# A change to a kernel

A Trainium2 kernel in Tile for eight cores. Each change is traced through the code before it is run; then its result is given, and at the end why.

## The inputs

From the reference program:

~~~python
D_MODEL = 1024
BATCH = 1
SEQ = 1024
DEPTH = 1
DEC_BATCH = 1
DEC_SEQ = 1024
PAST_LEN = 128
F_WIDTH = D_MODEL
F_GROUPS = 4
F_GROUP_DIM = F_WIDTH // F_GROUPS
H_WIDTH = D_MODEL
H_ORDER = 2
N_DIR = 2
SHORT_CONV = 3
FILT_EMB = 33
FILT_BANDS = (FILT_EMB - 1) // 2
FILT_HIDDEN = 64
N_BRANCH = 2
RMS_EPS = 1e-6
DECAY_TARGET = 1e-2
FAST_DECAY_PCT = 0.3
SLOW_DECAY_PCT = 1.5
PROJ_COLS = 2 * F_WIDTH + (H_ORDER + 1) * H_WIDTH + H_WIDTH + N_BRANCH * D_MODEL
kernel_name = "fourier_hyena_gated_encoder"
_drawn_inputs = setup_float32
def setup_float32(seed: int = 0) -> dict:
    key = jax.random.key(0)
    ks = jax.random.split(key, 20)
    f32 = jnp.float32
    nrm = lambda k, shape, s: jax.random.normal(k, shape, f32) * s
    base_decay = jnp.abs(jnp.linspace(math.log(DECAY_TARGET) / FAST_DECAY_PCT,
                                      math.log(DECAY_TARGET) / SLOW_DECAY_PCT,
                                      H_WIDTH, dtype=f32))
    decay = jnp.broadcast_to(base_decay, (DEPTH, N_DIR, H_ORDER, H_WIDTH))
    decay = decay + nrm(ks[11], (DEPTH, N_DIR, H_ORDER, H_WIDTH), 0.1)
    return {
        "x_prompt": nrm(ks[0], (BATCH, SEQ, D_MODEL), 1.0),
        "x_sample": nrm(ks[1], (DEC_BATCH, DEC_SEQ, D_MODEL), 1.0),
        "g_pre": 1.0 + nrm(ks[2], (DEPTH, D_MODEL), 0.02),
        "w_in": nrm(ks[3], (DEPTH, D_MODEL, PROJ_COLS), D_MODEL ** -0.5),
        "w_short": nrm(ks[4], (DEPTH, SHORT_CONV, 3 * H_WIDTH), SHORT_CONV ** -0.5),
        "filt_w1": nrm(ks[5], (DEPTH, FILT_EMB, FILT_HIDDEN), FILT_EMB ** -0.5),
        "filt_b1": nrm(ks[6], (DEPTH, FILT_HIDDEN), 0.1),
        "filt_freq1": 1.0 + nrm(ks[7], (DEPTH, FILT_HIDDEN), 0.05),
        "filt_w2": nrm(ks[8], (DEPTH, FILT_HIDDEN, FILT_HIDDEN), FILT_HIDDEN ** -0.5),
        "filt_b2": nrm(ks[9], (DEPTH, FILT_HIDDEN), 0.1),
        "filt_freq2": 1.0 + nrm(ks[10], (DEPTH, FILT_HIDDEN), 0.05),
        "filt_w3": nrm(ks[12], (DEPTH, FILT_HIDDEN, N_DIR * H_ORDER * H_WIDTH),
                       FILT_HIDDEN ** -0.5),
        "filt_decay": decay,
        "hyena_d": nrm(ks[13], (DEPTH, H_ORDER, H_WIDTH), 0.1),
        "w_fourier_out": nrm(ks[14], (DEPTH, F_WIDTH, D_MODEL), F_WIDTH ** -0.5),
        "w_hyena_out": nrm(ks[15], (DEPTH, H_WIDTH, D_MODEL), H_WIDTH ** -0.5),
        "b_merge": nrm(ks[16], (DEPTH, N_BRANCH * D_MODEL), 0.01),
        "w_out": nrm(ks[17], (DEPTH, D_MODEL, D_MODEL), D_MODEL ** -0.5),
        "g_post": 1.0 + nrm(ks[18], (DEPTH, D_MODEL), 0.02),
    }
def setup_float32(seed=0):
    import zlib
    import numpy as np
    out = dict(_drawn_inputs(seed))
    spreads = {}
    factors = {'w_short': 4.295,
     'filt_w1': 6.69,
     'filt_b1': 8.0,
     'filt_freq1': 8.0,
     'filt_w2': 6.327,
     'filt_b2': 8.0,
     'filt_freq2': 8.0,
     'filt_w3': 6.168,
     'filt_decay': 8.0,
     'hyena_d': 3.872,
     'w_hyena_out': 4.272,
     'b_merge': 8.0,
     'g_post': 12.266,
     'w_fourier_out': 3.627}
    for name, (base, spread) in spreads.items():
        noise = np.random.default_rng([zlib.crc32(name.encode()), seed]).standard_normal(out[name].shape)
        drawn = base * np.exp(spread * noise) if base else spread * noise
        out[name] = __import__('jax').numpy.asarray(drawn.astype(out[name].dtype))
    for name, factor in factors.items():
        out[name] = (out[name] * factor).astype(out[name].dtype)
    return out
def setup_inputs():
    return {k: jnp.asarray(v).astype(jnp.bfloat16) for k, v in setup_float32(0).items()}
~~~

## The kernel

This version passes the check below.

~~~python
import math
from contextlib import ExitStack
import ml_dtypes
import numpy as np
import concourse.bass as bass
from concourse import mybir
from concourse.kernels.custom_comms.mesh import tile_mesh_alltoall_device
from concourse.libnrt import CoreAddress, get_dma_mask_from_physical
from concourse.replica_groups import logical_to_physical_core_id
BF = mybir.dt.bfloat16
F32 = mybir.dt.float32
U16 = mybir.dt.uint16
ALU = mybir.AluOpType
ACTF = mybir.ActivationFunctionType
GROUPS = [list(range(8))]
NP_BF = ml_dtypes.bfloat16
L = 1024
MAGIC = float(1.5 * 2**23)
def input_shard_spec():
    rows = (None, ("core_a", "core_b", "hbm"), None)
    return {"x_prompt": rows, "x_sample": rows}
def _tiles(a):
    return a.reshape(-1, 128, a.shape[1]).transpose(1, 0, 2).reshape(128, -1)
def _constants():
    w0 = 2 * math.pi / L
    p = np.arange(128)
    n = np.arange(256)
    q = np.arange(256)
    Ce = np.cos(w0 * np.outer(n, 2 * q))
    Co = np.cos(w0 * np.outer(n, 2 * q + 1))
    Se = np.sin(w0 * np.outer(n, 2 * q))
    So = np.sin(w0 * np.outer(n, 2 * q + 1))
    So[0] = np.sin(math.pi * (2 * q + 1) / 2)
    k = np.concatenate([2 * q, 2 * q + 1])
    FC = np.cos(w0 * np.outer(n + 0.5, k))
    FS = np.sin(w0 * np.outer(n + 0.5, k))
    FS[:, 0] = (-1.0) ** n
    w = np.full(512, 1.0 / 512)
    w[0] = 1.0 / 1024
    IC = (FC * w).T
    IS = (FS * w).T
    c = {}
    c["kb"] = np.concatenate([_tiles(m) for m in (Ce, Co, Se, So)], axis=1)
    c["fcs"] = np.concatenate([_tiles(FC), _tiles(FS)], axis=1)
    c["ics"] = np.concatenate([_tiles(IC), _tiles(IS)], axis=1)
    t = np.arange(L)
    ft = []
    for par in range(2):
        ph = 2 * math.pi * (np.outer(n, 2 * q + par) % L) / L
        fc_, fs_ = np.cos(ph) / 32, np.sin(ph) / 32
        fs_[0] = (-1.0) ** q / 32
        ft += [_tiles(fc_), _tiles(fs_)]
    c["ft"] = np.concatenate(ft, axis=1)
    m = np.arange(256)
    four = []
    for half in range(2):
        kk = half * 64 + np.arange(64)
        pd = 2 * math.pi * (np.outer(m, kk) % 256) / 256
        cd = np.concatenate([np.cos(pd) / 16, np.sin(pd) / 16], axis=1)
        if half == 0:
            cd[:, 64] = np.cos(math.pi * m) / 16
        ch = np.concatenate([kk, [128 + 64 * half], 256 - kk[:0:-1]])
        pos = {x: i for i, x in enumerate(ch)}
        pm = np.zeros((128, 128))
        sc, sn = np.zeros((128, 128)), np.zeros((128, 128))
        for i, x in enumerate(ch):
            pm[pos[(256 - x) % 256], i] = 1.0
            if x == 128:
                sc[64, i] = 1.0
                continue
            f = min(x, 256 - x) - 64 * half
            sc[f, i] = 1.0
            if x > 0:
                sn[64 + f, i] = -1.0 if x < 128 else 1.0
        sg = np.where(np.arange(128) < (65 if half == 0 else 64), 1.0, -1.0)[:, None]
        four.append(np.concatenate([_tiles(cd), pm, sc, sn, sg], axis=1))
    c["four"] = np.stack(four)
    misc = np.zeros((128, 134))
    misc[:, 0] = (-1.0) ** p
    misc[:, 1:5] = ((-1.0) ** t[:512] / 32).reshape(4, 128).T
    misc[0, 5] = 1.0 / 32
    misc[:, 6:] = np.eye(128)
    c["misc"] = misc
    c["altrow"] = ((-1.0) ** q).reshape(1, 256)
    out = {key: np.ascontiguousarray(v.astype(NP_BF)) for key, v in c.items()}
    def feat(pos):
        bands = np.linspace(np.float32(1e-4), np.float32(15), 16, dtype=np.float32).astype(np.float64)
        ang = (2.0 * math.pi * pos / L)[:, None] * bands[None]
        z = np.concatenate([(pos / (L - 1))[:, None], np.cos(ang), -np.sin(ang)], axis=1)
        return z.T
    nn = np.concatenate([np.arange(-1, 257), np.arange(511, 769)]).astype(np.float64)
    out["z2"] = np.ascontiguousarray(np.concatenate([feat(nn), feat(1024 - nn)], axis=0).astype(np.float32))
    tt = np.zeros((128, 20), np.float32)
    for i in range(2):
        r = 128 * i + p
        for v, ps in enumerate((r, r - 1, 512 - r, 511 - r, 512 + r, 511 + r, 1024 - r, 1023 - r)):
            tt[:, v * 2 + i] = -ps / (L - 1.0)
    for v, ps in enumerate((256, 255, 768, 767)):
        tt[:, 16 + v] = -ps / (L - 1.0)
    out["tt"] = tt
    return out
def _gather_to_rank0(tc, cc, every, mine, sems):
    n = len(sems)
    w = mine.shape[1] // n
    for arm in tc.SwitchCoreId([mybir.EngineType.Pool], n=256):
        rank = arm.logical % 8
        phys = [logical_to_physical_core_id(arm.logical - rank + i, arm.node_id_4) for i in range(8)]
        masks = [get_dma_mask_from_physical(p, phys[0]) for p in phys]
        dst = CoreAddress.from_physical(phys[0])
        for j, sem in enumerate(sems):
            sl = slice(j * w, j * w + w)
            if rank == 0:
                cc.wait_inc(sem, sum(m.bit_count() for m in masks[1:]), acquire=[every[:, 1:8, sl]])
            else:
                cc.remote_dma(every[:, rank, sl], mine[:, sl], remote_sem=sem, pid=dst.pnc, routing_id=dst.rid, dma_engine_mask=masks[rank])
def kernel(tc, ins, outs):
    nc = tc.nc
    C = {k: nc.inline_tensor(v, name="const_" + k) for k, v in _constants().items()}
    w_in = ins["w_in"][0]
    w_in3 = w_in.rearrange("(k p) c -> p k c", p=128)
    xs = (ins["x_prompt"][0], ins["x_sample"][0])
    V = nc.vector
    TT = nc.vector.tensor_tensor
    with ExitStack() as es:
        P = lambda name, bufs=1: es.enter_context(tc.sbuf_pool(name=name, bufs=bufs))
        one = P("one")
        b16 = P("b16", 2)
        b8 = P("b8", 1)
        b4 = P("b4", 7)
        c4 = P("c4", 6)
        c2 = P("c2", 6)
        f2 = P("f2", 3)
        s2 = P("s2", 8)
        work = P("work", 2)
        ps = es.enter_context(tc.psum_pool(name="ps", bufs=3))
        pf = es.enter_context(tc.psum_pool(name="pf", bufs=3))
        pt = es.enter_context(tc.psum_pool(name="pt", bufs=2))
        def psum():
            return ps.tile([128, 512], F32, name="acc")
        def psumf():
            return pf.tile([128, 512], F32, name="accf")
        def psumt():
            return pt.tile([128, 1024], BF, name="tacc")
        def big(name):
            return b8.tile([128, 4096], BF, name=name, tag="b8")
        def wt(name):
            return b4.tile([128, 8, 256], BF, name=name, tag="b4")
        dma = nc.sync.dma_start
        dma2 = nc.scalar.dma_start
        dma3 = nc.gpsimd.dma_start
        EN = mybir.EngineType
        HEAD = tc.manual_schedule(engines={EN.PE, EN.DVE, EN.Activation, EN.SP})
        HEAD.__enter__()
        ones = one.tile([128, 128], BF, name="ones")
        V.memset(ones[:], 1.0)
        warm = one.tile([1, 2], F32, name="warm")
        V.memset(warm[:], 0.0)
        xown = [f2.tile([128, 1024], BF, name=f"xown{s}", tag="f2") for s in range(2)]
        misc = one.tile([128, 134], BF, name="misc")
        grow = f2.tile([1, 1024], BF, name="grow", tag="mir", bufs=1)
        arow = f2.tile([1, 512], BF, name="arow", tag="fy", bufs=1)
        z2 = c4.tile([66, 516], F32, name="z2", tag="c4")
        w1b = one.tile([66, 128], BF, name="w1b")
        w2b = one.tile([128, 128], BF, name="w2b")
        frow = f2.tile([1, 513], BF, name="frow", tag="fd", bufs=1)[:, 0:512].rearrange("p (i a b) -> p i a b", i=4, a=2)
        w3 = [one.tile([128, 4, 128], BF, name=f"w3{h}") for h in range(2)]
        tt = one.tile([128, 20], F32, name="tt")
        ad = one.tile([128, 4, 128], BF, name="ad")
        ident = misc[:, 6:134]
        onesf = one.tile([128, 128], F32, name="onesf")
        nhalf = one.tile([128, 1], F32, name="nhalf")
        hid = one.tile([128, 643], BF, name="hid")
        V.memset(w1b[:], 0.0)
        V.memset(w2b[:], 0.0)
        V.memset(nhalf[:], -0.5)
        V.memset(onesf[:], 1.0)
        for h in range(2):
            V.memset(w3[h][64 - 64 * h : 128 - 64 * h], 0.0)
        V.memset(hid[:, 516:643], 0.0)
        dma(out=xown[0][:], in_=xs[0])
        dma2(out=misc[:], in_=C["misc"][:, :])
        dma(out=xown[1][:], in_=xs[1])
        nc.scalar.activation(warm[:], warm[:], ACTF.Silu)
        dma2(out=grow[:], in_=ins["g_pre"][0:1, :])
        dma2(out=z2[:], in_=C["z2"][:, :])
        for h in range(2):
            dma2(out=w2b[64 * h : 64 * h + 64, 64 * h : 64 * h + 64], in_=ins["filt_w2"][0])
        for i, nm in enumerate(("filt_freq1", "filt_b1", "filt_b2", "filt_freq2")):
            if i < 2:
                dma3(out=frow[:, i], in_=ins[nm][0:1].unsqueeze(1).to_broadcast([1, 2, 64]))
                dma3(out=w1b[33 * i : 33 * i + 33, 64 * i : 64 * i + 64], in_=ins["filt_w1"][0])
        pid = nc.partition_id()
        half = pid % 2
        wsec = one.tile([128, 5, 8, 128], BF, name="wsec")
        COLS = (2048, 3072, 4096, 5120)
        def load_sec(e):
            dma(out=wsec[:, e], in_=w_in3[:, :, bass.ds(COLS[e] + pid * 128, 128)])
        load_sec(0)
        for i, nm in ((2, "filt_b2"), (3, "filt_freq2")):
            dma(out=frow[:, i], in_=ins[nm][0:1].unsqueeze(1).to_broadcast([1, 2, 64]))
        dcy = ins["filt_decay"][0].rearrange("a b c -> (a b) c")[:, bass.ds(pid * 128, 128)]
        dma(out=arow[:].rearrange("p (f c) -> p f c", f=4), in_=dcy.unsqueeze(0))
        for h in range(2):
            dma(
                out=w3[h][64 * h : 64 * h + 64],
                in_=ins["filt_w3"][0].rearrange("k (f c) -> k f c", c=1024)[:, :, bass.ds(pid * 128, 128)],
            )
        dma(out=tt[:], in_=C["tt"][:, :])
        wsh = one.tile([128, 3, 3], BF, name="wsh")
        def spin(n, acc):
            for i in range(n):
                nc.tensor.matmul(acc[:, 0:128], ones[:], ones[:], start=(i == 0), stop=(i == n - 1))
        spin(20, psumf())
        own = [one.tile([128, 8, 128], BF, name=f"own{s}") for s in range(2)]
        xnT = [b16.tile([128, 8, 8, 128], BF, name=f"xnT{s}", tag="b16") for s in range(2)]
        xg = [c4.tile([128, 8, 128], F32, name=f"xg{s}", tag="c4") for s in range(2)]
        f4 = one.tile([128, 4], F32, name="f4")
        w1f = one.tile([66, 128], F32, name="w1f")
        w2f = one.tile([128, 128], F32, name="w2f")
        ss = [work.tile([128, 1], F32, name="ss") for s in range(2)]
        tps = [psumt() for s in range(2)]
        for s in range(2):
            junk = s2.tile([128, 1024], BF, name="junk", tag="s2")
            nc.scalar.activation(junk[:], xown[s][:], ACTF.Square, scale=1.0 / 32, accum_out=ss[s][:])
            for kk in range(8):
                nc.tensor.transpose(tps[s][:, kk * 128 : kk * 128 + 128], xown[s][:, kk * 128 : kk * 128 + 128], ident)
            if s == 0:
                gacc = psumf()
                for kk in range(8):
                    nc.tensor.matmul(gacc[:, kk : kk + 1], grow[:, kk * 128 : kk * 128 + 128], ones[0:1, 0:1], start=True, stop=True)
                gT = one.tile([128, 8], F32, name="gT")
                V.tensor_scalar(ss[0][:], ss[0][:], 1e-6, None, ALU.add)
                V.tensor_copy(gT[:], gacc[:, 0:8])
        tp3 = [t[:].rearrange("p (k t) -> p k t", k=8) for t in tps]
        nc.scalar.copy(w1f[:], w1b[:])
        for kk in range(8):
            nc.scalar.activation(xg[1][:, kk], tp3[1][:, kk], ACTF.Copy, scale=gT[:, kk : kk + 1])
        def lift(s, h):
            cs = slice(4 * h, 4 * h + 4)
            TT(xg[s][:, cs], tp3[s][:, cs], gT[:, cs].unsqueeze(2).to_broadcast([128, 4, 128]), ALU.mult)
        rstd = [work.tile([128, 1], F32, name="rstd") for s in range(2)]
        diag = [work.tile([128, 128], F32, name="diag") for s in range(2)]
        def power(s):
            if s == 1:
                V.tensor_scalar(ss[s][:], ss[s][:], 1e-6, None, ALU.add)
            nc.gpsimd.tensor_tensor(rstd[s][:], ss[s][:], nhalf[:], ALU.pow)
        def factor(s):
            V.tensor_scalar(diag[s][:], ident, rstd[s][:], None, ALU.mult)
            bc = psumf()
            nc.tensor.matmul(bc[:, 0:128], onesf[:], diag[s][:], start=True, stop=True)
            return bc
        def scale(s, bc, cs):
            return TT(own[s][:, cs], xg[s][:, cs], bc[:, 0:128].unsqueeze(1).to_broadcast([128, cs.stop - cs.start, 128]), ALU.mult)
        h1 = c4.tile([128, 516], F32, name="h1", tag="c4")
        SC = 6.2831850
        def layer(w, x):
            ps_ = [psum() for b in range(2)]
            for b in range(2):
                nc.tensor.matmul(ps_[b][:, :258], w[:], x[:, 258 * b : 258 * b + 258], start=True, stop=True)
            return ps_
        def wave(ps_, f, f0, out):
            us = [c2.tile([128, 258], F32, name="u", tag="c2") for b in range(2)]
            rnd = [c2.tile([128, 258], F32, name="rnd", tag="c2") for b in range(2)]
            for b in range(2):
                V.tensor_scalar(us[b][:], ps_[b][:, :258], f4[:, f : f + 1], f4[:, f0 : f0 + 1], ALU.add, ALU.mult)
            for b in range(2):
                V.tensor_scalar(rnd[b][:], us[b][:], MAGIC, MAGIC, ALU.add, ALU.subtract)
            for b in range(2):
                TT(us[b][:], us[b][:], rnd[b][:], ALU.subtract)
                nc.scalar.activation(out[:, 258 * b : 258 * b + 258], us[b][:], ACTF.Sin, scale=SC)
        power(0)
        lift(0, 0)
        bc0 = factor(0)
        lift(0, 1)
        power(1)
        facc = psumf()
        for i in range(4):
            nc.tensor.matmul(facc[:, i : i + 1], frow[:, i].rearrange("p a b -> p (a b)"), ones[0:1, 0:1], start=True, stop=True)
        scale(0, bc0, slice(0, 4))
        V.tensor_copy(f4[:], facc[:, 0:4])
        V.tensor_scalar(f4[:, 0:4:3], f4[:, 0:4:3], 1.0 / (2 * math.pi), None, ALU.mult)
        l1 = layer(w1f, z2)
        aacc = psum()
        nc.tensor.matmul(aacc[:], ones[0:1, :], arow[:], start=True, stop=True)
        nc.scalar.activation(ad[:].rearrange("p f c -> p (f c)"), aacc[:], ACTF.Abs)
        nc.scalar.copy(w2f[:], w2b[:])
        bc1 = factor(1)
        wave(l1, 1, 0, h1)
        scale(0, bc0, slice(4, 8))
        scale(1, bc1, slice(0, 4))
        V.tensor_copy(wsec[0:1, 1, 0, 0:1], own[1][0:1, 3, 0:1])
        spin(18, pt.tile([128, 512], F32, name="tacc"))
        wave(layer(w2f, h1), 2, 3, hid)
        scale(1, bc1, slice(4, 8))
        for rows, c0 in ((slice(0, 64), 0), (slice(64, 128), 259), (slice(0, 64), 258), (slice(64, 128), 1)):
            V.memset(hid[rows, c0 : c0 + 1], 0.0)
        ttx = one.tile([128, 20], F32, name="ttx")
        V.scalar_tensor_tensor(ttx[:], hid[:, 496:516], 0.0, tt[:], ALU.mult, ALU.add)
        kb = c4.tile([128, 4, 2, 256], BF, name="kb", tag="c4")
        fcs = one.tile([128, 2, 2, 512], BF, name="fcs")
        ics = one.tile([128, 2, 4, 256], BF, name="ics")
        dcol = one.tile([128, 2], BF, name="dcol")
        bm = one.tile([128, 16], BF, name="bm")
        altrow = one.tile([128, 256], BF, name="altrow")
        nc.gpsimd.memset(altrow[:], 0.0)
        for ap in (wsec[0:1, 2, 0, 0:1], wsec[0:1, 3, 0, 0:1], kb[0:1, 0, 0, 0:1], fcs[0:1, 0, 0, 0:1], ics[0:1, 0, 0, 0:1], bm[0:1, 0:1], dcol[0:1, 0:1], altrow[0:1, 0:1], wsh[0:1, 0, 0:1]):
            V.tensor_copy(ap, own[1][0:1, 7, 0:1])
        HEAD.__exit__(None, None, None)
        load_sec(1)
        PARTS = ((0, 0, 4), (0, 4, 8), (1, 0, 8))
        with tc.collective(replica_groups=GROUPS, shared_outs=[xnT[0][:], xnT[1][:]], sems=3) as cc:
            for (s, k0, k1), sem in zip(PARTS, cc.sems):
                cc.remote_dma_broadcast_einops(
                    xnT[s][:].rearrange("p r k t -> p r (k t)")[:, :, k0 * 128 : k1 * 128],
                    own[s][:, k0:k1].rearrange("p k t -> p (k t)"),
                    remote_sem=sem,
                    repeat="R p f -> S p R f",
                )
            for (s, k0, k1), sem in zip(PARTS, cc.sems):
                cc.wait_inc(sem, 16, acquire=[xnT[s][:, :, k0:k1]])
        with nc.allow_non_contiguous_dma(reason="small"):
            dma(out=wsh[:], in_=ins["w_short"][0].rearrange("k (s c) -> c k s", c=1024)[bass.ds(pid * 128, 128)])
            dma(out=dcol[:], in_=ins["hyena_d"][0].rearrange("o c -> c o")[bass.ds(pid * 128, 128)])
        dma(out=kb[:].rearrange("p a b c -> p (a b c)"), in_=C["kb"][:, :])
        dma(out=altrow[0:1], in_=C["altrow"][:, :])
        load_sec(2)
        load_sec(3)
        dma(out=fcs[:].rearrange("p a b c -> p (a b c)"), in_=C["fcs"][:, :])
        dma(out=ics[:].rearrange("p a b c -> p (a b c)"), in_=C["ics"][:, :])
        with nc.allow_non_contiguous_dma(reason="small"):
            dma(out=bm[:], in_=ins["b_merge"][0].rearrange("(k p) -> p k", p=128))
        def inproj(sec, s, hf):
            acc = pre.pop((sec, s, hf), None)
            k0 = 4 if acc else 0
            acc = acc or psumf()
            for kk in range(k0, 8):
                mm_ = nc.tensor.matmul(acc[:], wsec[:, sec, kk], xnT[s][:, 4 * hf : 4 * hf + 4, kk], start=(kk == 0), stop=(kk == 7))
                first_mm.setdefault((sec, s, hf), mm_)
            return acc
        pps, first_mm, pre = {}, {}, {}
        def prefill(sec, hf):
            acc = pre[sec, 0, hf] = psumf()
            for kk in range(4):
                nc.tensor.matmul(acc[:], wsec[:, sec, kk], xnT[0][:, 4 * hf : 4 * hf + 4, kk], start=(kk == 0), stop=False)
        def hv_steps(sec, s, after=None):
            pp = f2.tile([128, 1026], BF, name="pp", tag="pp", bufs=3)
            nc.gpsimd.memset(pp[:, 0:1], 0.0)
            nc.gpsimd.memset(pp[:, 1025:1026], 0.0)
            pps[sec, s] = pp
            for hf in range(2):
                acc = inproj(sec, s, hf)
                with tc.issue_after(after[hf]) if after and after[hf] is not None else ExitStack():
                    (V.tensor_copy if sec < 2 and s == 0 else nc.scalar.copy)(pp[:, 1 + hf * 512 : 513 + hf * 512], acc[:])
                yield
        def hv_in(sec, s):
            for _ in hv_steps(sec, s):
                pass
        def hv(sec, s):
            if (sec, s) not in pps:
                hv_in(sec, s)
            pp = pps[sec, s]
            t1 = s2.tile([128, 1024], BF, name=f"hv{sec}{s}", tag="s2")
            nc.scalar.activation(t1[:], pp[:, 1:1025], ACTF.Copy, scale=wshf[:, 1, sec : sec + 1])
            for tap, o in ((0, 0), (2, 2)):
                a0 = f2.tile([128, 1024], BF, name="a0", tag="f2")
                V.tensor_scalar(a0[:], pp[:, o : o + 1024], wshf[:, tap, sec : sec + 1], None, ALU.mult)
                TT(t1[:], t1[:], a0[:], ALU.add)
            return t1
        def gate_in(s):
            hgs = f2.tile([128, 1024], BF, name="hgs", tag="hgs", bufs=2)
            for hf in range(2):
                acc = inproj(3, s, hf)
                nc.scalar.activation(hgs[:, hf * 512 : hf * 512 + 512], acc[:], ACTF.Silu)
            return hgs
        hold = ExitStack()
        w3f = [t[:].rearrange("p f c -> p (f c)") for t in w3]
        adf = ad[:].rearrange("p f c -> p (f c)")
        asc, desc = 0, 1
        VAR = ((asc, 0, 1), (asc, 1, 0), (desc, 0, 259), (desc, 1, 260), (asc, 0, 259), (asc, 1, 258), (desc, 0, 1), (desc, 1, 2))
        Hb = big("H")
        H = Hb[:].rearrange("p (v i c) -> p v i c", v=8, i=2)
        def steps():
            for sec in range(2):
                yield from hv_steps(sec, 0, ((None, hts[1].ins), (hts[2].ins, hts[4].ins if len(hts) > 4 else None))[sec])
        hts = []
        v0 = steps()
        PEONLY = tc.manual_schedule(engines={mybir.EngineType.PE})
        PEONLY.__enter__()
        prefill(0, 0)
        prefill(0, 1)
        for v in range(8):
            rows, d_, c0 = VAR[v]
            ev = work.tile([128, 2, 256], BF, name="ev", bufs=3)
            pp = psum()
            for i in range(2):
                evx = nc.scalar.activation(ev[:, i], adf[:, d_ * 256 : d_ * 256 + 256], ACTF.Exp, scale=ttx[:, v * 2 + i : v * 2 + i + 1])
                nc.tensor.matmul(
                    pp[:, i * 256 : i * 256 + 256], hid[:, c0 + 128 * i : c0 + 128 * i + 128], w3f[rows][:, d_ * 256 : d_ * 256 + 256], start=True, stop=True
                )
            taps = TT(H[:, v], pp[:].rearrange("p (a b) -> p a b", a=2), ev[:], ALU.mult)
            hts.append(taps)
            for _ in range({2: 3, 4: 1}.get(v, 0)):
                next(v0, None)
        PEONLY.__exit__(None, None, None)
        e5 = c2.tile([1, 4, 256], BF, name="e5", tag="c2")
        h5 = c2.tile([1, 4, 256], BF, name="h5", tag="c2")
        hold.enter_context(tc.issue_after(evx.ins))
        for b in range(2):
            p5 = psum()
            for d_ in range(2):
                v = 2 * b + d_
                nc.scalar.activation(e5[:, v], adf[0:1, d_ * 256 : d_ * 256 + 256], ACTF.Exp, scale=ttx[0:1, 16 + v : 17 + v])
                o = (257, 256, 515, 514)[v]
                nc.tensor.matmul(p5[:, d_ * 256 : d_ * 256 + 256], hid[:, o : o + 128], w3f[asc][:, d_ * 256 : d_ * 256 + 256], start=True, stop=True)
            TT(h5[:, 2 * b : 2 * b + 2], p5[0:1].rearrange("p (a b) -> p a b", a=2), e5[:, 2 * b : 2 * b + 2], ALU.mult)
        hold.close()
        hv_in(0, 1)
        h5a = c2.tile([128, 4, 256], BF, name="h5a", tag="c2")
        nc.gpsimd.memset(h5a[:], 0.0)
        V.tensor_single_scalar(h5a[0:1].bitcast(U16), h5[:].bitcast(U16), 0x7FFF, ALU.bitwise_and)
        habs = [c4.tile([128, 2048], BF, name=f"habs{i}", tag="c4") for i in range(2)]
        for i in range(2):
            ab_ = nc.scalar.activation(habs[i][:], Hb[:, i * 2048 : i * 2048 + 2048], ACTF.Abs)
        hold.enter_context(tc.issue_after(ab_.ins))
        h0 = gate_in(0)
        hold.close()
        nxt = hv_steps(1, 1)
        next(nxt)
        pn = psum()
        for o in range(2):
            for i in range(16):
                nc.tensor.matmul(pn[:, o : o + 1], habs[i // 8][:, (i % 8) * 256 + o * 128 : (i % 8) * 256 + o * 128 + 128], ones[:, 0:1], start=(i == 0), stop=False)
            for v in range(4):
                pn_last = nc.tensor.matmul(pn[:, o : o + 1], h5a[:, v, o * 128 : o * 128 + 128], ones[:, 0:1], start=False, stop=(v == 3))
        with tc.issue_after(pn_last.ins):
            next(nxt)
        wfv = wt("wfv")
        wfT = wt("wfT")[:].rearrange("p (a b) c -> p a (b c)", a=2)
        dma(out=wfv[:], in_=w_in3[:, :, bass.ds((pid // 2) * 256, 256)])
        four = one.tile([128, 641], BF, name="four")
        dma(out=four[:], in_=C["four"][bass.ds(half, 1)].rearrange("o p f -> (o p) f"))
        cd = four[:, 0:256].rearrange("p (k c) -> p k c", k=2)
        perm, sel = four[:, 256:384], four[:, 384:640]
        dma(out=wsec[:, 4, :, 0:64], in_=w_in3[:, :, bass.ds(1024 + (pid // 2) * 256 + half * 64, 64)])
        dma(out=wsec[:, 4, :, 65:128], in_=w_in3[:, :, bass.ds(1024 + (pid // 2) * 256 + 129 + 64 * ((pid + 1) % 2), 63)])
        with nc.allow_non_contiguous_dma(reason="one column"):
            dma(out=wsec[:, 4, :, 64:65], in_=w_in3[:, :, bass.ds(1024 + (pid // 2) * 256 + 128 + half * 64, 1)])
        ft = wt("ft")[:].rearrange("p (a m i) l -> p a m i l", a=2, m=2)
        dma(out=ft.rearrange("p a m i l -> p (a m i l)"), in_=C["ft"][:, :])
        hold.enter_context(tc.issue_after(first_mm[1, 1, 1].ins))
        for cti in range(2):
            tp = psumt()
            for kk in range(8):
                nc.tensor.transpose(tp[:, kk * 128 : kk * 128 + 128], wfv[:, kk, cti * 128 : cti * 128 + 128], ident)
            nc.scalar.copy(wfT[:, cti], tp[:])
        wab = one.tile([128, 8, 128], BF, name="wab")
        for kk in range(0, 8, 4):
            acc = psumf()
            for b in range(4):
                for cti in range(2):
                    nc.tensor.matmul(acc[:, b * 128 : b * 128 + 128], wfT[:, cti, (kk + b) * 128 : (kk + b) * 128 + 128], cd[:, cti], start=(cti == 0), stop=(cti == 1))
            nc.scalar.copy(wab[:, kk : kk + 4], acc[:].rearrange("p (a b) -> p a b", a=4))
        hold.close()
        rn = one.tile([128, 2], F32, name="rn")
        dn = one.tile([128, 2], BF, name="dn")
        dnr = one.tile([1, 256], BF, name="dnr")
        wshf = one.tile([128, 3, 3], F32, name="wshf")
        with tc.issue_after(taps.ins):
            V.tensor_copy(wshf[:], wsh[:])
        PAIRS = (
            ((H[:, 0:3:2], H[:, 1:4:2]), (0, 1)),
            ((H[:, 3:0:-2], H[:, 5:8:2]), (1, 3)),
            ((H[:, 4:7:2], H[:, 2::-2]), (2, 0)),
        )
        Q = []
        for kn in range(3):
            (a, b), (xa, xb) = PAIRS[kn]
            F = c4.tile([128, 2, 2, 512], BF, name="F", tag="c4")
            f_ = lambda x: x.rearrange("p v i c -> p v (i c)")
            TT(F[:, 0], f_(a), f_(b), ALU.add)
            TT(F[:, 1], f_(a), f_(b), ALU.subtract)
            q_ = c4.tile([128, 4, 512], BF, name="Qk", tag="c4")
            TT(q_[:, 0:2], F[:, :, 0], F[:, :, 1], ALU.add)
            TT(q_[:, 2:4], F[:, :, 0], F[:, :, 1], ALU.subtract)
            TT(q_[0:1, 3, 0:256], h5[:, xa], h5[:, xb], ALU.add)
            TT(q_[0:1, 1, 0:256], h5[:, xa], h5[:, xb], ALU.subtract)
            if kn:
                TT(q_[:], q_[:], Q[0][:], ALU.subtract)
            Q.append(q_)
        K0 = one.tile([128, 2, 2, 4, 128], BF, name="K0")
        KD = one.tile([128, 2, 2, 4, 2, 128], BF, name="KD")
        K0B = one.tile([1, 2, 128], BF, name="K0B")
        KDB = one.tile([1, 2, 2, 128], BF, name="KDB")
        def spectrum(kn, m):
            for par in range(2):
                mat = 2 * m + par
                qi = (0, 2, 3, 1)[mat]
                pk = psum()
                for b in range(2):
                    for i in range(2):
                        nc.tensor.matmul(
                            pk[:, b * 256 : b * 256 + 256], kb[:, mat, i, b * 128 : b * 128 + 128], Q[kn][:, qi, i * 256 : i * 256 + 256], start=(i == 0), stop=(i == 1 and mat > 0)
                        )
                    if mat == 0:
                        nc.tensor.matmul(pk[:, b * 256 : b * 256 + 256], altrow[:, b * 128 : b * 128 + 128], Q[kn][:, 3, 0:256], start=False, stop=True)
                src = pk[:].rearrange("p (q o c) -> p o q c", q=2, o=2)
                for o in range(2):
                    dst = K0[:, o, m, 2 * par : 2 * par + 2] if kn == 0 else KD[:, o, m, 2 * par : 2 * par + 2, kn - 1]
                    nc.scalar.copy(dst, src[:, o])
            if m == 0:
                pk = psum()
                for i in range(2):
                    nc.tensor.matmul(pk[:, 0:256], misc[:, 0:128], Q[kn][:, 0, i * 256 : i * 256 + 256], start=(i == 0), stop=False)
                nc.tensor.matmul(pk[:, 0:256], ident, Q[kn][:, 3, 0:256], start=False, stop=True)
                nc.scalar.copy(K0B[:] if kn == 0 else KDB[:, :, kn - 1], pk[0:1, :256].rearrange("p (o c) -> p o c", o=2))
        for kn in range(3):
            spectrum(kn, 1)
        V.reciprocal(rn[:], pn[:, 0:2])
        TT(dn[:], dcol[:], pn[:, 0:2], ALU.mult)
        pd = psum()
        for o in range(2):
            nc.tensor.matmul(pd[:, o * 128 : o * 128 + 128], dn[:, o : o + 1].to_broadcast([128, 128]), ident, start=True, stop=True)
        nc.scalar.copy(dnr[:], pd[0:1, 0:256])
        for kn in range(3):
            rw = Q[kn][0:1, 0:3:2, 0:256]
            TT(rw, rw, dnr[:].unsqueeze(1).to_broadcast([1, 2, 256]), ALU.subtract if kn else ALU.add)
            spectrum(kn, 0)
        blk = lambda t: t[:].rearrange("p (b t) -> p b t", b=2)
        marks, gate_src = [], []
        def forward(o, s, hi, lo, copy=nc.scalar.copy):
            eo = c2.tile([128, 2, 2, 256], BF, name="eo", tag="c2")
            TT(eo[:, 0], hi, lo, ALU.add)
            marks.append(TT(eo[:, 1], hi, lo, ALU.subtract))
            if o == 1:
                gate_src.append(eo[0:1, 0, 0, 0:1])
            tp = psumt()
            for m in range(2):
                for jt in range(2):
                    for b in range(2):
                        c0 = ((m * 2 + jt) * 2 + b) * 128
                        nc.tensor.transpose(tp[:, c0 : c0 + 128], eo[:, m, b, jt * 128 : jt * 128 + 128], ident)
            eoT = c2.tile([128, 1024], BF, name="eoT", tag="c2")
            copy(eoT[:], tp[:])
            U = c4.tile([128, 2, 4, 2, 128], BF, name="U", tag="c4")
            for m in range(2):
                for hq in range(2):
                    acc = psum()
                    for b in range(2):
                        qt = hq * 2 + b
                        for jt in range(2):
                            c0 = (m * 2 + jt) * 256
                            nc.tensor.matmul(acc[:, b * 256 : b * 256 + 256], fcs[:, m, jt, qt * 128 : qt * 128 + 128], eoT[:, c0 : c0 + 256], start=(jt == 0), stop=(jt == 1))
                    nc.scalar.copy(U[:, m, hq * 2 : hq * 2 + 2, ::-1], acc[:].rearrange("p (q b c) -> p q b c", q=2, b=2))
            return U
        def multiply(o, U):
            Us = c2.tile([128, 2, 4, 128], BF, name="Us", tag="c2")
            TT(Us[:], U[:, :, :, 0], U[:, :, :, 1], ALU.add)
            A = c4.tile([128, 2, 4, 2, 128], BF, name="A", tag="c4")
            B = c4.tile([128, 2, 4, 2, 128], BF, name="B", tag="c4")
            TT(A[:], KD[:, o], U[:], ALU.mult)
            TT(B[:], KD[:, o], U[:, ::-1], ALU.mult)
            TT(B[0:1, 0, 0], KDB[:, o], U[0:1, 1, 0], ALU.mult)
            a_ = c2.tile([128, 2, 4, 128], BF, name="a_", tag="c2")
            b_ = c2.tile([128, 2, 4, 128], BF, name="b_", tag="c2")
            TT(a_[:], K0[:, o], Us[:], ALU.mult)
            TT(b_[:], K0[:, o], Us[:, ::-1], ALU.mult)
            TT(b_[0:1, 0, 0], K0B[:, o], Us[0:1, 1, 0], ALU.mult)
            TT(a_[:, 0], a_[:, 0], a_[:, 1], ALU.subtract)
            TT(a_[:, 1], b_[:, 0], b_[:, 1], ALU.add)
            Y = A
            TT(Y[:, 0], A[:, 0], A[:, 1], ALU.subtract)
            TT(Y[:, 1], B[:, 0], B[:, 1], ALU.add)
            for m in range(2):
                TT(Y[:, m], Y[:, m], a_[:, m].unsqueeze(2).to_broadcast([128, 4, 2, 128]), ALU.add)
            return Y
        def inverse(o, Y):
            EO = c2.tile([128, 2, 2, 256], BF, name="EO", tag="c2")
            for b in range(2):
                acc = psum()
                for m in range(2):
                    for i in range(4):
                        nc.tensor.matmul(acc[:, m * 256 : m * 256 + 256], Y[:, m, i, b], ics[:, m, i], start=(i == 0), stop=(i == 3))
                nc.scalar.activation(EO[:, b], acc[:].rearrange("p (m j) -> p m j", m=2), ACTF.Copy, scale=rn[:, o : o + 1])
            yy = c2.tile([128, 2, 2, 256], BF, name="yy", tag="c2")
            TT(yy[:, 0], EO[:, :, 0], EO[:, :, 1], ALU.add)
            TT(yy[:, 1], EO[:, :, 0], EO[:, :, 1], ALU.subtract)
            return yy
        def first(s):
            v_ = blk(vt[s])
            return forward(0, s, v_[:, :, 256:512], v_[:, :, 255::-1], V.tensor_copy)
        def middle(s, Y):
            yy = inverse(0, Y)
            g_ = blk(x1[s])
            zz = work.tile([128, 2, 2, 256], BF, name="zz", bufs=1)
            TT(zz[:, 0], yy[:, 0], g_[:, :, 256:512], ALU.mult)
            TT(zz[:, 1], yy[:, 1], g_[:, :, 255::-1], ALU.mult)
            return forward(1, s, zz[:, 0], zz[:, 1])
        vt = [hv(0, s) for s in range(2)]
        U0, U1 = first(0), first(1)
        x1 = [hv(1, s) for s in range(2)]
        sg = one.tile([128, 1], F32, name="sg")
        nsg = one.tile([128, 1], F32, name="nsg")
        with tc.issue_after(marks[1].ins):
            V.tensor_copy(sg[:], four[:, 640:641])
            V.tensor_scalar(nsg[:], four[:, 640:641], -1.0, None, ALU.mult)
        x2 = []
        zhT = [one.tile([128, 8, 128], BF, name=f"zhT{s}") for s in range(2)]
        def gated(s, hgs):
            x_ = hv(2, s)
            TT(x_[:], x_[:], hgs[:], ALU.mult)
            x2.append(x_)
        def last(s, Y):
            yy = inverse(1, Y)
            zh = x2[s]
            g_ = blk(zh)
            TT(g_[:, :, 256:512], yy[:, 0], g_[:, :, 256:512], ALU.mult)
            TT(g_[:, :, 0:256], yy[:, 1, :, ::-1], g_[:, :, 0:256], ALU.mult)
            tile_mesh_alltoall_device(tc, zhT[s][:], zh[:].rearrange("p (r t) -> p r t", r=8), replica_groups=GROUPS)
        zfT = [one.tile([128, 8, 128], BF, name=f"zfT{s}") for s in range(2)]
        def fourier(s):
            ab = [psumf(), psumf()]
            for hf in range(2):
                for kk in range(8):
                    nc.tensor.matmul(ab[hf][:], wab[:, kk], xnT[s][:, 4 * hf : 4 * hf + 4, kk], start=(kk == 0), stop=(kk == 7))
            fd = f2.tile([128, 513], BF, name="fd", tag="fd", bufs=1)
            mir = f2.tile([128, 512], F32, name="mir", tag="mir", bufs=1)
            nc.scalar.copy(mir[:], ab[1][:])
            V.scalar_tensor_tensor(fd[:, 1:512], mir[:, 511:0:-1], sg[:], ab[0][:, 1:512], ALU.mult, ALU.add)
            V.tensor_copy(fd[:, 0:1], ab[0][:, 0:1])
            V.tensor_copy(fd[:, 512:513], mir[:, 0:1])
            ff = f2.tile([128, 2, 256], BF, name="ff", tag="fy", bufs=1)
            for a, sc_ in enumerate((sg, nsg)):
                V.scalar_tensor_tensor(ff[:, a], fd[:, 512:256:-1], sc_[:], fd[:, 0:256], ALU.mult, ALU.add)
            yield
            LCS = f2.tile([128, 4, 256], BF, name="LCS", tag="LCS", bufs=1)
            for i in range(0, 4, 2):
                acc = psumf()
                for b in range(2):
                    nc.tensor.matmul(acc[:, b * 256 : b * 256 + 256], ff[:, i // 2, b * 128 : b * 128 + 128], sel, start=True, stop=True)
                nc.scalar.copy(LCS[:, i : i + 2], acc[:].rearrange("p (a b) -> p a b", a=2))
            acc = pt.tile([128, 512], F32, name="tacc")
            nc.tensor.matmul(acc[:, 0:256], fd[:, 256:384], sel, start=True, stop=True)
            nc.scalar.copy(LCS[0:1, 0:4:2, 128:256], acc[0:1, 0:256].rearrange("p (a b) -> p a b", a=2))
            yield
            acc = psumf()
            for a in range(2):
                for i in range(2):
                    for m in range(2):
                        nc.tensor.matmul(acc[:, a * 256 : a * 256 + 256], LCS[:, 2 * a + i, m * 128 : m * 128 + 128], ft[:, a, m, i], start=(i + m == 0), stop=(i + m == 2))
            fy = f2.tile([128, 512], BF, name="fy", tag="fy", bufs=1)
            nc.scalar.copy(fy[:].rearrange("p (l a) -> p a l", a=2), acc[:].rearrange("p (a l) -> p a l", a=2))
            acm = psumf()
            for i in range(2):
                nc.tensor.matmul(acm[:, 0:1], LCS[:, i, 0:128], misc[:, 1 + i : 2 + i], start=(i == 0), stop=False)
            nc.tensor.matmul(acm[:, 0:1], LCS[:, 0, 128:256], misc[:, 5:6], start=False, stop=True)
            fym = work.tile([128, 1], F32, name="fym")
            nc.scalar.copy(fym[:], acm[:, 0:1])
            yield
            fgs = s2.tile([128, 1024], BF, name=f"zf{s}", tag="s2")
            for hf in range(2):
                ac2 = psumf()
                for kk in range(8):
                    nc.tensor.matmul(ac2[:], wsec[:, 4, kk], xnT[s][:, 4 * hf : 4 * hf + 4, kk], start=(kk == 0), stop=(kk == 7))
                nc.scalar.activation(fgs[:, hf * 512 : hf * 512 + 512], ac2[:], ACTF.Silu)
            acp = psumf()
            nc.tensor.matmul(acp[:, 0:511], perm, fy[:, 1:512], start=True, stop=True)
            zf = fgs
            TT(zf[:, 0:512], fy[:], fgs[:, 0:512], ALU.mult)
            V.tensor_scalar(zf[:, 512:513], fgs[:, 512:513], fym[:], None, ALU.mult)
            TT(zf[:, 513:1024], acp[:, 510::-1], fgs[:, 513:1024], ALU.mult)
            tile_mesh_alltoall_device(tc, zfT[s][:], zf[:].rearrange("p (r t) -> p r t", r=8), replica_groups=GROUPS)
            yield
        bmh = one.tile([128, 16], F32, name="bmh")
        gtb = []
        def merge_gates():
            gtb.append(big("gt")[:].rearrange("p (g s c) -> p g s c", g=16, s=2))
            gt = gtb[0]
            with tc.issue_after(marks[1].ins):
                V.tensor_scalar(bmh[:], bm[:], 0.5, None, ALU.mult)
            for j in range(8):
                wm = wt(f"wm{j}")
                dma(out=wm[:], in_=w_in3[:, :, 6144 + j * 256 : 6400 + j * 256])
                acc = psumf()
                for b in range(2):
                    for s in range(2):
                        for kk in range(8):
                            c0 = b * 256 + s * 128
                            nc.tensor.matmul(acc[:, c0 : c0 + 128], wm[:, kk, b * 128 : b * 128 + 128], own[s][:, kk], start=(kk == 0), stop=(kk == 7))
                for b in range(2):
                    g = 2 * j + b
                    nc.scalar.activation(gt[:, g].rearrange("p s c -> p (s c)"), acc[:, b * 256 : b * 256 + 256], ACTF.Tanh, scale=0.5, bias=bmh[:, g : g + 1])
                yield
        mg = merge_gates()
        fo = [fourier(s) for s in range(2)]
        step = lambda *gs: [next(g, None) for g in gs]
        Y0 = multiply(0, U0)
        hv_in(2, 0)
        U0 = middle(0, Y0)
        step(fo[0])
        Y1 = multiply(0, U1)
        step(mg)
        step(fo[0])
        hv_in(2, 1)
        h1 = gate_in(1)
        U1 = middle(1, Y1)
        gated(0, h0)
        step(fo[0])
        Y0 = multiply(1, U0)
        step(fo[0], mg)
        step(fo[1], mg)
        last(0, Y0)
        gated(1, h1)
        step(fo[1], mg)
        Y1 = multiply(1, U1)
        step(fo[1], mg)
        step(fo[1], mg)
        last(1, Y1)
        step(mg, mg, mg)
        gt = gtb[0]
        wfo = [wt(f"wfo{j}") for j in range(4)]
        who = [wt(f"who{j}") for j in range(4)]
        wo = [c4.tile([128, 2, 1024], BF, name=f"wo{j}", tag="c4") for j in range(4)]
        wfs = ins["w_fourier_out"][0].rearrange("(g x) c -> x g c", x=256)
        for j in range(4):
            cs = slice(256 * j, 256 * j + 256)
            for hf in range(2):
                dst = wfo[j][:, hf::2]
                dma(out=dst[0:64], in_=wfs[64 * hf : 64 * hf + 64, :, cs])
                dma(out=dst[65:128], in_=wfs[193 - 64 * hf : 256 - 64 * hf, :, cs])
                dma(out=dst[64:65], in_=wfs[128 + 64 * hf : 129 + 64 * hf, :, cs])
        for j in range(4):
            dma(out=who[j][:], in_=ins["w_hyena_out"][0].rearrange("(k p) c -> p k c", p=128)[:, :, 256 * j : 256 * j + 256])
        for j in range(4):
            dma(out=wo[j][:], in_=ins["w_out"][0].rearrange("(k p) c -> p k c", p=128)[:, 2 * j : 2 * j + 2])
        gpost = one.tile([128, 1024], BF, name="gpost", tag="gbc")
        V.tensor_copy(gpost[0:1, 0:1], gate_src[0])
        dma(out=gpost[:], in_=ins["g_post"][0:1, :].to_broadcast([128, 1024]))
        every = [xnT[s][:].rearrange("p r k t -> p r (k t)") for s in range(2)]
        with tc.collective(replica_groups=GROUPS, shared_outs=every, sems=9) as cc:
            passed = cc.remote_sem_update_broadcast(cc.sems[8]).ins
            cc.wait_inc(cc.sems[8], passed.remote_sem_inc(), acquire=every)
            mfs = [s2.tile([128, 8, 128], BF, name=f"mf{s}", tag="s2") for s in range(2)]
            for j in range(4):
                acc = psumf()
                for s in range(2):
                    for b in range(2):
                        c0 = s * 256 + b * 128
                        for R in range(8):
                            nc.tensor.matmul(acc[:, c0 : c0 + 128], wfo[j][:, R, b * 128 : b * 128 + 128], zfT[s][:, R], start=(R == 0), stop=(R == 7))
                for s in range(2):
                    V.scalar_tensor_tensor(
                        mfs[s][:, 2 * j : 2 * j + 2], gt[:, 2 * j : 2 * j + 2, s], 1.0, acc[:, s * 256 : s * 256 + 256].rearrange("p (a b) -> p a b", a=2), ALU.add, ALU.mult
                    )
            sl_ = lambda hf: slice(hf * 512, hf * 512 + 512)
            def hyena(s, g):
                mm = c2.tile([128, 4, 128], BF, name=f"mm{s}{g}", tag="c2")
                acc = psumf()
                for b in range(4):
                    for R in range(8):
                        o = (b % 2) * 128
                        nc.tensor.matmul(acc[:, b * 128 : b * 128 + 128], who[2 * g + b // 2][:, R, o : o + 128], zhT[s][:, R], start=(R == 0), stop=(R == 7))
                V.scalar_tensor_tensor(mm[:], gt[:, 8 + 4 * g : 12 + 4 * g, s], 1.0, acc[:].rearrange("p (a b) -> p a b", a=4), ALU.add, ALU.mult)
                return mm, TT(mm[:], mm[:], mfs[s][:, 4 * g : 4 * g + 4], ALU.add)
            def project(s, mm):
                xr = f2.tile([128, 1024], BF, name="xr", tag="f2")
                dma(out=xr[:], in_=xs[s])
                og = [f2.tile([128, 512], F32, name="og", tag=t, bufs=1) for t in ("mir", "LCS")]
                ssq = work.tile([128, 2], F32, name="ssq")
                accs = [psumf(), psumf()]
                for hf, cts in ((0, range(4)), (1, range(1)), (0, range(4, 8)), (1, range(1, 8))):
                    for ct in cts:
                        nc.tensor.matmul(accs[hf][:], mm[ct // 4][:, ct % 4], wo[ct // 2][:, ct % 2, sl_(hf)], start=(ct == 0), stop=(ct == 7))
                for hf in range(2):
                    junk = f2.tile([128, 512], BF, name="junk2", tag="f2")
                    nc.scalar.activation(junk[:], accs[hf][:], ACTF.Square, scale=1.0 / 64, accum_out=ssq[:, hf : hf + 1])
                    V.scalar_tensor_tensor(og[hf][:], accs[hf][:], 0.5, gpost[:, sl_(hf)], ALU.mult, ALU.mult)
                    if hf == 0:
                        V.tensor_scalar(ssq[:, 0:1], ssq[:, 0:1], 1e-6, None, ALU.add)
                rs = work.tile([128, 1], F32, name="rs")
                TT(ssq[:, 0:1], ssq[:, 0:1], ssq[:, 1:2], ALU.add)
                nc.gpsimd.tensor_tensor(rs[:], ssq[:, 0:1], nhalf[:], ALU.pow)
                return og, rs, xr
            def finish(s, og, rs, xr):
                res = f2.tile([128, 1024], BF, name="res", tag="f2")
                for q in range(4):
                    sl = slice(q * 256, q * 256 + 256)
                    V.scalar_tensor_tensor(res[:, sl], og[q // 2][:, q % 2 * 256 : q % 2 * 256 + 256], rs[:], xr[:, sl], ALU.mult, ALU.add)
                _gather_to_rank0(tc, cc, every[s], res[:], cc.sems[4 * s : 4 * s + 4])
                dma(out=outs[s][0, 0:128], in_=res[:])
                ov = outs[s][0].rearrange("(r p) f -> p r f", p=128)
                for q in range(4):
                    sl = slice(q * 256, q * 256 + 256)
                    (dma2 if s == 1 and q % 2 else dma)(out=ov[:, 1:8, sl], in_=every[s][:, 1:8, sl])
            TAIL = tc.manual_schedule(engines={EN.PE, EN.DVE})
            TAIL.__enter__()
            p0 = project(0, [hyena(0, g)[0] for g in range(2)])
            m10, _ = hyena(1, 0)
            finish(0, *p0)
            m11, _ = hyena(1, 1)
            p1 = project(1, [m10, m11])
            finish(1, *p1)
            TAIL.__exit__(None, None, None)
~~~

## The check

Each version is built for the chip and then run in the instruction-level simulator with its race detector on. The run must end, and the outputs must be finite and agree with the reference within bounds. A version can fail by a data race, a semaphore race, a deadlock, NaN or inf, wrong values, a read of memory that it has not written, or a refusal by the build. The simulator fills memory that was never written with NaN and refuses most reads of bytes that still belong to an earlier tile. Tile gives a tile its slot at its first write; tiles of one tag take their slots in the order in which the code first writes them, while other ready work may be reordered; a deadlock over slots is found when the kernel is built.

## Change 1, to the kernel above

~~~diff
--- before.py
+++ after.py
@@ -740,17 +740,13 @@
             passed = cc.remote_sem_update_broadcast(cc.sems[8]).ins
             cc.wait_inc(cc.sems[8], passed.remote_sem_inc(), acquire=every)
             mfs = [s2.tile([128, 8, 128], BF, name=f"mf{s}", tag="s2") for s in range(2)]
-            for j in range(4):
+            def waves(s, g):
                 acc = psumf()
-                for s in range(2):
-                    for b in range(2):
-                        c0 = s * 256 + b * 128
-                        for R in range(8):
-                            nc.tensor.matmul(acc[:, c0 : c0 + 128], wfo[j][:, R, b * 128 : b * 128 + 128], zfT[s][:, R], start=(R == 0), stop=(R == 7))
-                for s in range(2):
-                    V.scalar_tensor_tensor(
-                        mfs[s][:, 2 * j : 2 * j + 2], gt[:, 2 * j : 2 * j + 2, s], 1.0, acc[:, s * 256 : s * 256 + 256].rearrange("p (a b) -> p a b", a=2), ALU.add, ALU.mult
-                    )
+                for b in range(4):
+                    o = (b % 2) * 128
+                    for R in range(8):
+                        nc.tensor.matmul(acc[:, b * 128 : b * 128 + 128], wfo[2 * g + b // 2][:, R, o : o + 128], zfT[s][:, R], start=(R == 0), stop=(R == 7))
+                V.scalar_tensor_tensor(mfs[s][:, 4 * g : 4 * g + 4], gt[:, 4 * g : 4 * g + 4, s], 1.0, acc[:].rearrange("p (a b) -> p a b", a=4), ALU.add, ALU.mult)
             sl_ = lambda hf: slice(hf * 512, hf * 512 + 512)
             def hyena(s, g):
                 mm = c2.tile([128, 4, 128], BF, name=f"mm{s}{g}", tag="c2")
@@ -760,7 +756,8 @@
                         o = (b % 2) * 128
                         nc.tensor.matmul(acc[:, b * 128 : b * 128 + 128], who[2 * g + b // 2][:, R, o : o + 128], zhT[s][:, R], start=(R == 0), stop=(R == 7))
                 V.scalar_tensor_tensor(mm[:], gt[:, 8 + 4 * g : 12 + 4 * g, s], 1.0, acc[:].rearrange("p (a b) -> p a b", a=4), ALU.add, ALU.mult)
-                return mm, TT(mm[:], mm[:], mfs[s][:, 4 * g : 4 * g + 4], ALU.add)
+                TT(mm[:], mm[:], mfs[s][:, 4 * g : 4 * g + 4], ALU.add)
+                return mm
             def project(s, mm):
                 xr = f2.tile([128, 1024], BF, name="xr", tag="f2")
                 dma(out=xr[:], in_=xs[s])
@@ -793,10 +790,12 @@
                     (dma2 if s == 1 and q % 2 else dma)(out=ov[:, 1:8, sl], in_=every[s][:, 1:8, sl])
             TAIL = tc.manual_schedule(engines={EN.PE, EN.DVE})
             TAIL.__enter__()
-            p0 = project(0, [hyena(0, g)[0] for g in range(2)])
-            m10, _ = hyena(1, 0)
+            for g in range(2):
+                waves(0, g)
+            p0 = project(0, [hyena(0, g) for g in range(2)])
+            waves(1, 0)
             finish(0, *p0)
-            m11, _ = hyena(1, 1)
-            p1 = project(1, [m10, m11])
+            waves(1, 1)
+            p1 = project(1, [hyena(1, g) for g in range(2)])
             finish(1, *p1)
             TAIL.__exit__(None, None, None)
~~~

### Trace

1. The diff, hunk by hunk.
 - The `for j in range(4)` loop, which ran ahead of `TAIL`, becomes a function `waves(s, g)`. It touches one `psumf()` bank (tag `accf`, 3 buffers), `wfo[2g]` and `wfo[2g+1]` (tag `b4`), `zfT[s]`, `gt[:, 4g:4g+4, s]` and `mfs[s][:, 4g:4g+4]` (tag `s2`).
 - `hyena` returns only `mm`; its `TT` becomes a statement.
 - The call order inside `TAIL` becomes waves(0,0), waves(0,1), hyena(0,0), hyena(0,1), project 0, waves(1,0), finish 0, waves(1,1), hyena(1,0), hyena(1,1), project 1, finish 1. No semaphore is changed.

2. Does the new indexing compute the same product? The old code put weight tile j, half b, into mf block 2j+b. The new code has j = 2g + b//2 and o = (b%2)*128, so the block is 2j + b%2 = 4g + b.
 - First trip g=0, b=0: `wfo[0]`, columns 0..127, block 0.
 - Middle trip g=0, b=3: `wfo[1]`, columns 128..255, block 3.
 - Last trip g=1, b=3: `wfo[3]`, columns 128..255, block 7.
 The gate is `gt[:, 4g:4g+4, s]`, shape [128,4,128], and `acc` viewed with a=4 has the same shape. The values agree.

3. Is the accumulation in the bank sound? Each b is a group of 8 matmuls with `start=(R == 0)` and `stop=(R == 7)`, run one after another on disjoint columns. The Trainium skill's page "PSUM — Partial Sum Buffer" says that a first matmul clears the written-bits of the whole bank but not the data. By the time group b+1 starts, group b has all its terms, so nothing is lost. The output is 512 fp32 values, exactly one bank.

4. Are the operands of the new vector instruction legal? It has one PSUM tensor (`acc`) and one SBUF tensor (`gt`), an immediate 1.0, and a bf16 SBUF output. The PSUM page allows one PSUM tensor input. All operands start at partition 0.

5. Is `mfs[s]` written before it is read? hyena(0,0) reads blocks 0..3 of `mfs[0]`, written by waves(0,0), and hyena(0,1) reads 4..7, written by waves(0,1). For s=1, waves(1,0) and waves(1,1) both precede the two hyena(1,g). The callers drop `[0]` (s=0) or the unpacking into `m10, _` and `m11, _` (s=1) and receive `mm` itself, so the return types match.

6. Do the `accf` banks suffice? The order of first writes is waves(0,0), waves(0,1), hyena(0,0), hyena(0,1), two for project 0, waves(1,0), and so on. Each of the first four is emptied by one vector instruction in the same order, and project 0 holds two of three. This tag alone makes no cycle.

7. `c2` has 6 buffers and now holds at most the two `mm` tiles of one s. The `f2` order stays xr, junk2, junk2, res per s. `mir` and `LCS` are rewritten by project 1 after finish 0 has read them. `s2` takes `mf0`, then `mf1`, with the earlier `zf` tiles and the `hv` tiles of section 2 ending at their exchanges, and the other `hv` tiles ending in `first` and `middle`. Nothing closes into a cycle here.

8. `b4` holds the weights, and the lifetime of `wfo` has changed. The lines are `b4 = P("b4", 7)`, `wfo = [wt(f"wfo{j}") for j in range(4)]` and `who = [wt(f"who{j}") for j in range(4)]`. That is 8 tiles of one tag with 7 slots. Their first writes come in code order: wfo0, wfo1, wfo2, wfo3, who0, who1, who2, who3. The earlier users (`wfv`, `wfT`, `ft`, `wm0..7`) have their last reads before, so they can all give way. Seven slots then hold wfo0..3 and who0..2, and the DMA into who3 needs one of those seven tiles to end.

9. In the old code, what released it? The loop trip j=0 read `wfo[0]` for both s=0 and s=1, with no `who` tile needed. After that trip wfo0 ended, and who3 took its slot before hyena(0,1) read it. So 8 tiles over 7 slots was workable there.

10. In the new code, when does each of the seven end?
 - wfo0 and wfo1: last read in waves(1,0).
 - wfo2 and wfo3: last read in waves(1,1).
 - who0 and who1: last read in hyena(1,0).
 - who2: last read in hyena(1,1).
 Every one of these follows hyena(0,1) in the code. hyena(0,1) with b=2 and b=3 reads `who[2 * g + b // 2]` = `who[3]`.

11. Could waves(1,0) run ahead of hyena(0,1) and break the tie? `TAIL = tc.manual_schedule(engines={EN.PE, EN.DVE})` keeps the PE in the written order, so the matmuls of waves(1,0) stay behind those of hyena(0,1) and project 0. The `accf` tag says the same on its own: its 3 buffers go to hyena(0,1)'s accumulator and project 0's two before that of waves(1,0), and none of these three can end without who3. Nor can another s=1 call help, since all of them are later still.

12. The cycle is complete: the who3 DMA waits for the end of wfo0 (or of any other of the seven). wfo0 ends with waves(1,0), which is behind hyena(0,1) on the PE. hyena(0,1) waits for the who3 DMA. No runtime timing enters this cycle.

13. The remaining places: `zfT[1]` and `zhT[1]` come from exchanges started before `TAIL`, and the gather semaphores keep their order and counts. They add no earlier fault. The forecast is that the build finds a slot deadlock over tag `b4`, certain on every schedule, before any value is computed.

Verdict before the run: it deadlocks (chance of passing: 3 in 100).

### Result

The version deadlocked.

~~~text
concourse.bass_interp.DeadlockException: Deadlock detected!
Tile who3_1775 (needed by I-1807, InstDMACopy from kernel.py::732) is waiting for a slot of tag 'b4' of pool 'b4' (bufs=7); all of that tag's slots are held by wfo0_1768, wfo1_1769, wfo2_1770, wfo3_1771, who0_1772, who1_1773, who2_1774.
If the tiles on a line above must be live at the same time, raise bufs= for their tag or give some of them another tag.
Core 0, ins I-1945, InstMatmult from kernel.py::757 deadlocked waiting for instruction I-1807, InstDMACopy from kernel.py::732 to complete in instruction I-1945
Core 0, ins I-1946, InstMatmult from kernel.py::757 deadlocked waiting for instruction I-1807, InstDMACopy from kernel.py::732 to complete in instruction I-1946
Core 0, ins I-1946, InstMatmult from kernel.py::757 deadlocked waiting for instruction I-1945, InstMatmult from kernel.py::757 to start in instruction I-1946
Core 0, ins I-1947, InstMatmult from kernel.py::757 deadlocked waiting for instruction I-1946, InstMatmult from kernel.py::757 to start in instruction I-1947
Core 0, ins I-1950, InstMatmult from kernel.py::757 deadlocked waiting for instruction I-1807, InstDMACopy from /
~~~

## Trying a fix

Steps 8 to 12 found it: the message's `who3_1775` lacks a `b4` slot (bufs=7), and I-1945 at kernel.py::757 waits for its DMA I-1807. One held tile must end before `hyena(0, 1)`; `waves(1, 0)`, called earlier, ends wfo0 and wfo1 without another 4 KiB slot.

~~~diff
--- before.py
+++ after.py
@@ -793,6 +793,6 @@
             for g in range(2):
                 waves(0, g)
+            waves(1, 0)
             p0 = project(0, [hyena(0, g) for g in range(2)])
-            waves(1, 0)
             finish(0, *p0)
             waves(1, 1)
~~~

The three calls of `waves` ahead of `hyena(0, 0)` need no `who` tile, so wfo0 and wfo1 end and who3 gets a slot in time. `waves(1, 1)` stays after finish 0. Both `mf` tiles live early, as in the passing kernel, and each `accf` bank of the waves and hyena calls ahead of project 0 is emptied by one vector instruction. A fault hidden behind the first deadlock is the remaining risk, a small one since tags, space and semaphore counts are unchanged. Chance of passing: 92 in 100.

The patched version passed the check.

The run confirms that ending wfo0 and wfo1 early is enough for who3 to get its slot; the patched version was not run on a chip. The patch cures the fault for the check, with the seven slots kept. It gives up part of the change: `waves(1, 0)` no longer stands between project 0 and finish 0, so on the PE project 0 follows a read of `zfT[1]`. `waves(1, 1)` keeps its later place.

## Why change 1 failed

The rule, from the message and the stated first-write order: a tile that waits for a slot of a full tag needs one holder whose last use can complete without the waiting tile. Where both are read on one engine in fixed order, as here, the holder's last read must precede the first read of the waiting tile. Before the change, the loop's trip j=0 gave that: it read `wfo[0]` for both s, ahead of `TAIL` and without any `who` tile, and so ended it.

On a chip. The build stops while the instructions are being ordered, so no program exists and nothing reaches a chip.

The trace in hindsight. The forecast was right, and steps 8 to 12 decided it. The last reads listed in step 10 agree with the code. The patched version bears out the indexing of step 2 and the writing of `mfs` before its reads in step 5. It moves `waves(1, 0)` ahead of the hyena calls, so it does not test the exact `accf` order that step 6 lists.

To carry over. When a loop that consumed tiles for both halves is split so that one half comes later, list each tile's new last read. If a tag has fewer slots than tiles, check that a holder can end without the tile that waits for its slot. Where one engine reads both in fixed order, the holder's last read must come before that tile's first read.
